# A change to a kernel

A Trainium2 kernel in raw Bass. Each change is traced through the code before it is run; then its result is given, and at the end why.

## The inputs

From the reference program:

~~~python
D_MODEL = 2048
BATCH = 1
SEQ = 256
DEPTH = 1
CHUNK = 64
HEAD_DIM = 64
N_HEADS_A = 16
N_HEADS_B = 16
N_KV_B = 4
A_LEFT_CHUNKS = 8
REL_CLIP = 128
B_WINDOW = 128
B_LEFT_CHUNKS = B_WINDOW // CHUNK - 1
T5_BUCKETS = 32
T5_MAX_DIST = 128
N_GROUPS = 4
EXPERTS_PER_GROUP = 8
D_EXPERT = 512
D_A = N_HEADS_A * HEAD_DIM
D_B = N_HEADS_B * HEAD_DIM
D_KV_B = N_KV_B * HEAD_DIM
D_MIX = D_A + D_B
D_IN = 3 * D_A + D_B + 2 * D_KV_B
ALPHA = (2 * DEPTH) ** 0.25
BETA = (8 * DEPTH) ** -0.25
LN_EPS = 1e-5
RMS_EPS = 1e-6
NEG = -1e30
kernel_name = "hymba_chunked_swa_hiermoe_deepnorm"
_drawn_inputs = setup_inputs
def setup_inputs(seed: int = 0) -> dict:
    key = jax.random.key(seed)
    ks = jax.random.split(key, 24)
    f32 = jnp.float32
    sd = D_MODEL ** -0.5
    nrm = lambda k, shape, scale: jax.random.normal(k, shape, f32) * scale
    x = nrm(ks[0], (BATCH, SEQ, D_MODEL), 1.0)
    w_q_a = nrm(ks[1], (DEPTH, D_MODEL, D_A), sd)
    w_k_a = nrm(ks[2], (DEPTH, D_MODEL, D_A), sd)
    w_v_a = nrm(ks[3], (DEPTH, D_MODEL, D_A), sd * BETA)
    w_q_b = nrm(ks[4], (DEPTH, D_MODEL, D_B), sd)
    w_k_b = nrm(ks[5], (DEPTH, D_MODEL, D_KV_B), sd)
    w_v_b = nrm(ks[6], (DEPTH, D_MODEL, D_KV_B), sd * BETA)
    w_in = jnp.concatenate([w_q_a, w_k_a, w_v_a, w_q_b, w_k_b, w_v_b], axis=-1)
    return {
        "x": x,
        "w_in": w_in,
        "rel_bias_a": nrm(ks[7], (DEPTH, N_HEADS_A, 2 * REL_CLIP + 1), 0.1),
        "sinks_b": nrm(ks[8], (DEPTH, N_HEADS_B), 0.5),
        "gain_a": 1.0 + nrm(ks[9], (DEPTH, D_A), 0.01),
        "gain_b": 1.0 + nrm(ks[10], (DEPTH, D_B), 0.01),
        "w_out": nrm(ks[11], (DEPTH, D_MIX, D_MODEL), BETA * D_MIX ** -0.5),
        "ln1_g": 1.0 + nrm(ks[12], (DEPTH, D_MODEL), 0.01),
        "ln1_b": nrm(ks[13], (DEPTH, D_MODEL), 0.01),
        "w_group": nrm(ks[14], (DEPTH, D_MODEL, N_GROUPS), sd),
        "b_group": nrm(ks[15], (DEPTH, N_GROUPS), 0.01),
        "w_router": nrm(ks[16], (DEPTH, D_MODEL, N_GROUPS * EXPERTS_PER_GROUP), sd),
        "b_router": nrm(ks[17], (DEPTH, N_GROUPS, EXPERTS_PER_GROUP), 0.01),
        "w_gate": nrm(ks[18], (DEPTH, N_GROUPS, EXPERTS_PER_GROUP, D_MODEL, D_EXPERT), BETA * sd),
        "w_up": nrm(ks[19], (DEPTH, N_GROUPS, EXPERTS_PER_GROUP, D_MODEL, D_EXPERT), BETA * sd),
        "w_down": nrm(ks[20], (DEPTH, N_GROUPS, EXPERTS_PER_GROUP, D_EXPERT, D_MODEL), BETA * D_EXPERT ** -0.5),
        "ln2_g": 1.0 + nrm(ks[21], (DEPTH, D_MODEL), 0.01),
        "ln2_b": nrm(ks[22], (DEPTH, D_MODEL), 0.01),
        "t5_bias": nrm(ks[23], (N_HEADS_B, T5_BUCKETS), 0.1),
    }
def setup_inputs(seed=0):
    import zlib
    import numpy as np
    out = dict(_drawn_inputs(seed))
    spreads = {}
    factors = {'sinks_b': 8.0,
     'gain_a': 93.867,
     'gain_b': 170.279,
     'ln1_g': 5.478,
     'ln1_b': 17.314,
     'b_group': 200.0,
     'b_router': 27.003,
     'ln2_g': 171.148,
     'ln2_b': 173.83}
    for name, (base, spread) in spreads.items():
        noise = np.random.default_rng([zlib.crc32(name.encode()), seed]).standard_normal(out[name].shape)
        drawn = base * np.exp(spread * noise) if base else spread * noise
        out[name] = __import__('jax').numpy.asarray(drawn.astype(out[name].dtype))
    for name, factor in factors.items():
        out[name] = (out[name] * factor).astype(out[name].dtype)
    return out
~~~

## The kernel

This version passes the check below. Parts that the changes do not touch are left out, as marked.

~~~python
import concourse.bass as bass
from concourse import mybir
from contextlib import ExitStack
import numpy as np
P = 128
CHUNK = 64
SEQ = 256
TILES = SEQ // P
D = 2048
KC = D // P
HALF = D // 2
HEADS = 32
HEADS_A = 16
HD = 64
# ... lines 15 to 17 left out
GROUPS = 4
EPG = 8
EXPERTS = GROUPS * EPG
FE = 512
FC = FE // P
ALPHA = 2.0 ** 0.25
# ... lines 24 to 26 left out
SLOTS = 4
UNIT = KC * 512
IN_UNITS = 9
OUT_UNITS = D // 512
# ... lines 31 to 37 stand in the diff
    def bucket(rel):
        nb = T5_BUCKETS // 2
        exact = nb // 2
        n = abs(rel)
        if n >= exact:
            scale = np.float32(np.log(T5_MAX_DIST / exact))
# ... lines 44 to 54 left out
def build(nc, x, w_in, rel_bias_a, sinks_b, gain_a, gain_b, w_out, ln1_g, ln1_b, w_group, b_group,
          w_router, b_router, w_gate, w_up, w_down, ln2_g, ln2_b, t5_bias, out):
    f32 = mybir.dt.float32
    i32 = mybir.dt.int32
    u32 = mybir.dt.uint32
    ALU = mybir.AluOpType
# ... lines 61 to 69 stand in the diff
            return ctx.enter_context(nc.sbuf_tensor(name, shape, dt))
        def sem(name):
            return ctx.enter_context(nc.semaphore(name))
        ring = sb("ring", [P, SLOTS, UNIT])
        reg_x = sb("reg_x", [P, 4096])
        reg_t = sb("reg_t", [P, 4096])
        reg_q = sb("reg_q", [P, 4096])
        reg_v = sb("reg_v", [P, 4608])
        work = sb("work", [P, 4, EXT])
        ident = sb("ident", [P, P])
        before = sb("before", [P, P])
        ones = sb("ones", [P, P])
        w_route = sb("w_route", [P, KC, GROUPS + EXPERTS])
        b_route = sb("b_route", [P, GROUPS + EXPERTS])
        gains = sb("gains", [P, KC])
        gain_rows = sb("gain_rows", [KC, P])
# ... lines 86 to 95 stand in the diff
        kA = reg_x[:, 0:2048].rearrange("p (c n) -> p c n", n=SEQ)
        kB = reg_x[:, 2048:3072].rearrange("p (v c n) -> p v c n", v=2, n=SEQ)
        xT = reg_t[:, :].rearrange("p (c n) -> p c n", n=SEQ)
        o_sb = reg_t[:, :].rearrange("p (t d) -> p t d", t=TILES)
# ... lines 100 to 102 left out
        v_sb = reg_v[:, 0:2560].rearrange("p (t d) -> p t d", t=TILES)
        bias = reg_v[:, 2560:4608].rearrange("p (b h k) -> p b h k", b=2, h=BIAS_GROUP)
# ... lines 105 to 118 stand in the diff
        consts_landed = sem("consts_landed")
        tables_landed = sem("tables_landed")
        ext_built = sem("ext_built")
# ... lines 122 to 130 stand in the diff
        consts_made = sem("consts_made")
        dve_step = sem("dve_step")
# ... lines 133 to 159 left out
        ln_var = sem("ln_var")
        ln_root = sem("ln_root")
# ... lines 162 to 168 stand in the diff
        logits = sem("logits")
        route_in = sem("route_in")
        route_exp = sem("route_exp")
        members = sem("members")
# ... lines 173 to 188 stand in the diff
        hT_ready = sem("hT_ready")
        exp_ready = sem("exp_ready")
# ... lines 191 to 202 stand in the diff
        win_v = w_in[0].rearrange("(c p) n -> p c n", p=P)
        wout_v = w_out[0].rearrange("(c p) n -> p c n", p=P)
# ... lines 205 to 208 left out
        out_v = out[0].rearrange("(t p) d -> p t d", p=P)
        fills = []
        for u in range(IN_UNITS):
# ... lines 212 to 214 left out
                fills += [(u, "k", 0), (u, "k", 1)] + [(u, "vb", t) for t in range(TILES)]
            else:
# ... lines 217 to 222 stand in the diff
        def moe_slot(s, m):
            return (MOE_UNIT0 + 3 * s + m) % SLOTS
# ... lines 225 to 227 left out
        at = [0]
        def scratch(n):
            v = wk[:, at[0]:at[0] + TILES * n].rearrange("p (t n) -> p t n", t=TILES)
            at[0] += TILES * n
            return v
        NR = GROUPS + EXPERTS
        lg = scratch(NR)
        tie_g, hot_g, dist_g = scratch(GROUPS), scratch(GROUPS), scratch(GROUPS)
        tie_e, hot1, hot2, e_sel, e_cut = (scratch(EPG) for _ in range(5))
# ... lines 237 to 255 stand in the diff
            return tiles(ap)[:, :, ::-1]
        def proj_out(n, scale_copy):
            u, kind, c = fills[n]
            bank = ps[:, n % PROJ_BANKS, :]
# ... lines 260 to 270 left out
        def layer_norm_act(act, a, which):
            for t in range(TILES):
                n = which * TILES + t
                act.wait_ge(ln_var, n + 1)
# ... lines 275 to 281 stand in the diff
        @block.sync
        def _(sp):
            sp.dma_start(x_sb, x_v).then_inc(x_landed, 16)
            for u in range(MOE_UNIT0):
                if u == SLOTS - 1:
                    sp.wait_ge(ext_stored, 16)
                if u >= SLOTS:
                    sp.wait_ge(unit_read, u - SLOTS + 1)
                src = win_v[:, :, u * 512:(u + 1) * 512] if u < IN_UNITS else \
                    wout_v[:, :, (u - IN_UNITS) * 512:(u - IN_UNITS + 1) * 512]
                sp.dma_start(slot_view(u, 512), src).then_inc(landed[u % SLOTS], 16)
            def expert_unit(e, s, m):
# ... lines 294 to 296 left out
                sp.dma_start(slot_view(slot, 2048 if m == 2 else 512), src).then_inc(landed[slot], 16)
            for s, m in ((0, 0), (0, 1), (0, 2), (1, 0)):
                sp.wait_ge(unit_read, MOE_UNIT0 + 3 * s + m - SLOTS + 1)
                expert_unit(s, s, m)
            sp.wait_ge(blocks_ready, 1)
            def later_expert(e, s):
                if s != 1 or not isinstance(e, int):
                    ends = sp.value_load(blocks[0:1, bass.ds(e + (EXPERTS - 1), 1)], min_val=1, max_val=64)
                    sp.wait_ge(y_filled, ends * 2)
                    expert_unit(e, s, 0)
                ends = sp.value_load(blocks[0:1, bass.ds(e + EXPERTS, 1)], min_val=1, max_val=64)
                sp.wait_ge(gate_filled, ends)
                expert_unit(e, s, 1)
                sp.wait_ge(up_filled, ends)
                expert_unit(e, s, 2)
            for s in (1, 2, 3):
                later_expert(s, s)
# ... lines 314 to 332 stand in the diff
                pool.wait_ge(pool_step, done[0])
            g.memset(ones[:, :], 1.0).then_inc(pool_step, 1)
            g.memset(ident[:, :], 0.0).then_inc(pool_step, 1)
            pool.wait_ge(pool_step, 2)
            g.affine_select(out=ident[:, :], in_=ident[:, :], compare_op=ALU.not_equal, fill=1.0, base=0,
                            pattern=[[-1, P]], channel_multiplier=1).then_inc(consts_made, 1)
# ... lines 339 to 352 stand in the diff
                    pool.wait_ge(rowmax, (grp - 1) * BIAS_GROUP)
                src = bass.AP(ext_dram, grp * BIAS_GROUP * EXT, [[1, P], [EXT, BIAS_GROUP], [1, SEQ]])
                pool.dma_start(bias[:, grp % 2], src).then_inc(bias_landed[grp % 2], 16)
                pool.wait_ge(bias_landed[grp % 2], 16 * (grp // 2 + 1))
                if grp * BIAS_GROUP >= HEADS_A:
                    step(g.memset(bias[:, grp % 2, :, 0:CHUNK], NEG))
# ... lines 359 to 407 stand in the diff
            done = [0]
            def step(ins):
                done[0] += 1
                ins.then_inc(act_step, 1)
                act.wait_ge(act_step, done[0])
# ... lines 413 to 439 left out
            for h in range(HEADS):
                w = h % 2
                act.wait_ge(rowmax, h + 1)
                if h >= HEADS_A:
                    a.activation(small[:, 8 + w:9 + w], sinks[:, h - HEADS_A:h - HEADS_A + 1], ACT.Exp,
                                 bias=small[:, 4 + 2 * w:5 + 2 * w]).then_inc(probs, 1)
                    a.activation(small[:, 10 + w:11 + w], sinks[:, h - HEADS_A:h - HEADS_A + 1], ACT.Exp,
                                 bias=small[:, 5 + 2 * w:6 + 2 * w]).then_inc(probs, 1)
                a.activation(work[:, w, 0:P], work[:, w, 0:P], ACT.Exp, bias=small[:, 4 + 2 * w:5 + 2 * w],
                             accum_out=small[:, 12 + 2 * w:13 + 2 * w]).then_inc(probs, 1)
                a.activation(work[:, w, P:EXT], work[:, w, P:EXT], ACT.Exp, bias=small[:, 5 + 2 * w:6 + 2 * w],
                             accum_out=small[:, 13 + 2 * w:14 + 2 * w]).then_inc(probs, 1)
            act.wait_ge(heads_norm, HEADS)
            act.dma_start(x_sb, x_v).then_inc(x_again, 16)
            act.dma_start(ln_gb[:, 0, :], ln1_g.broadcast_to([P, D])).then_inc(ln_landed, 16)
            act.dma_start(ln_gb[:, 1, :], ln1_b.broadcast_to([P, D])).then_inc(ln_landed, 16)
            for t in range(TILES):
                for gr in range(2):
                    a.activation(ps[:, 4 + 2 * gr:6 + 2 * gr, :],
                                 o_sb[:, t, gr * 1024:(gr + 1) * 1024].rearrange("p (b n) -> p b n", b=2), ACT.Square,
                                 accum_out=small[:, 20 + 2 * t + gr:21 + 2 * t + gr]).then_inc(sumsq, 1)
                    act.wait_ge(sumsq, 2 * t + gr + 1)
            act.wait_ge(mean_ready, 1)
            a.activation(small[:, 28:32], small[:, 24:28], ACT.Sqrt).then_inc(root_ready, 1)
            for n in range(1, KC // 2, 2):
                act.wait_ge(oT_filled, n + 1)
                for c in range(2):
                    ins = a.activation(tiles(oT[:, 2 * n + c, :]), reversed_tiles(ps[:, n % 4, c * SEQ:(c + 1) * SEQ]), ACT.Copy,
                                       scale=gains[:, 2 * n + c:2 * n + c + 1])
                ins.then_inc(oT_act, 1)
# ... lines 470 to 482 stand in the diff
            a.activation(dist_g, dist_g, ACT.Exp).then_inc(route_exp, 1)
# ... lines 484 to 506 stand in the diff
            v = nc.vector
            done = [0]
            def step(ins):
                done[0] += 1
                ins.then_inc(dve_step, 1)
                dve.wait_ge(dve_step, done[0])
# ... lines 513 to 525 left out
            for n in range(1, NF, 2):
                dve.wait_ge(proj_filled, n + 1)
                proj_out(n, lambda o, i, s: v.tensor_scalar(o, i, s, None, ALU.mult)).then_inc(proj_dve, 1)
# ... lines 529 to 535 stand in the diff
                dve.wait_ge(bias_masked, h // BIAS_GROUP + 1)
                if h >= 2:
                    dve.wait_ge(probsT, h - 1)
                bh = bias[:, h // BIAS_GROUP % 2, h % BIAS_GROUP, :]
# ... lines 540 to 546 left out
                if h < HEADS_A:
                    v.tensor_scalar(neg, small[:, 2 * w:2 * w + 2], -1.0, None, ALU.mult).then_inc(rowmax, 1)
                else:
                    v.tensor_scalar(neg, small[:, 2 * w:2 * w + 2], sinks[:, h - HEADS_A:h - HEADS_A + 1], -1.0,
                                    ALU.max, ALU.mult).then_inc(rowmax, 1)
            def after_exp(h):
# ... lines 553 to 559 left out
                v.tensor_copy(work[:, 2 + w, :], ps[:, T_BANK[w], 0:EXT]).then_inc(probsT_sb, 1)
            def after_pv(h):
                w = h % 2
                dve.wait_ge(heads_out, h + 1)
                for t in range(TILES):
                    ins = v.tensor_scalar(o_sb[:, t, h * HD:(h + 1) * HD], ps[:, O_BANK[w], t * HD:(t + 1) * HD],
# ... lines 566 to 582 left out
            for n in range(0, KC // 2, 2):
                dve.wait_ge(oT_filled, n + 1)
                for c in range(2):
                    ins = v.tensor_scalar(tiles(oT[:, 2 * n + c, :]), reversed_tiles(ps[:, n % 4, c * SEQ:(c + 1) * SEQ]),
                                          gains[:, 2 * n + c:2 * n + c + 1], None, ALU.mult)
                ins.then_inc(oT_dve, 1)
            dve.wait_ge(resid_scaled, 1)
            for u in range(OUT_UNITS):
                for t in range(TILES):
# ... lines 592 to 594 left out
                    v.tensor_tensor(z, ps[:, 4 + n % 4, :], z, ALU.add).then_inc(out_added, 1)
                    dve.wait_ge(out_added, n + 1)
                    step(v.bn_stats(stats[:, t, u, :], z))
            def layer_norm(which):
                for t in range(TILES):
# ... lines 600 to 602 left out
                    v.reciprocal(small[:, 38 + t:39 + t], small[:, 36 + t:37 + t]).then_inc(ln_var, 1)
                for t in range(TILES):
                    n = which * TILES + t
                    mv = small[:, 32 + 2 * t:34 + 2 * t]
                    dve.wait_ge(ln_root, n + 1)
                    v.scalar_tensor_tensor(out=small[:, 42 + t:43 + t], in0=mv[:, 0:1], scalar=-1.0,
                                           in1=small[:, 40 + t:41 + t], op0=ALU.mult, op1=ALU.mult).then_inc(ln_shift, 1)
# ... lines 610 to 617 stand in the diff
                dve.wait_ge(x1T_filled, n + 1)
                v.tensor_copy(x1T[:, 2 * n:2 * n + 2, :], ps[:, n % 4, :].rearrange("p (c n) -> p c n", n=SEQ)
                              ).then_inc(x1T_dve, 1)
            dve.wait_ge(consts_made, 3)
            def bc(col, n):
# ... lines 623 to 629 stand in the diff
            lgg = lg[:, :, 0:GROUPS]
            step(v.tensor_reduce(g_max, lgg, axis=AX, op=ALU.max))
            v.tensor_tensor(dist_g, lgg, bc(g_max, GROUPS), ALU.subtract).then_inc(route_in, 1)
# ... lines 633 to 655 left out
            for t in range(TILES):
                for hot, m in ((hot1, mem1), (hot2, mem2)):
                    ins = v.tensor_tensor(m[:, t, :].rearrange("p (g e) -> p g e", g=GROUPS),
# ... lines 659 to 661 left out
            v.tensor_tensor(mem, mem1, mem2, ALU.add).then_inc(members, 1)
            dve.wait_ge(route_exp, 2)
            step(v.tensor_reduce(g_sum, dist_g, axis=AX, op=ALU.add))
            step(v.reciprocal(g_prob, g_sum))
            step(v.tensor_scalar(denom, ratio, 1.0, None, ALU.add))
# ... lines 667 to 679 stand in the diff
            v.tensor_scalar(cc[:, 1:2], cnt, float(BLOCK), 1.0, ALU.is_gt, ALU.add)
            v.tensor_scalar(cc[:, 2:3], cnt, 2.0 * BLOCK, None, ALU.is_gt)
# ... lines 682 to 745 stand in the diff
            p = nc.tensor
            def turn(dst_bank, n, src, sem_, free_act, free_dve):
                if n >= 4:
                    pe.wait_ge(free_act if n % 2 else free_dve, (n - 4) // 2 + 1)
                for c in range(2):
                    for t in range(TILES):
                        ins = p.transpose(ps[:, dst_bank + n % 4, c * SEQ + t * P:c * SEQ + (t + 1) * P],
                                          src[:, t, (2 * n + c) * P:(2 * n + c + 1) * P], ident[:, :])
                ins.then_inc(sem_, 1)
            pe.wait_ge(consts_made, 3)
# ... lines 756 to 760 left out
            for n, (u, kind, c) in enumerate(fills):
# ... lines 762 to 766 left out
                bank = ps[:, n % PROJ_BANKS, :]
                for kc in range(KC):
                    st, sp_ = kc == 0, kc == KC - 1
                    if kind in ("qk", "k"):
                        ins = p.matmul(bank[:, 0:SEQ], w[:, kc, c * P:(c + 1) * P], xT[:, kc, :], start=st, stop=sp_)
                    elif kind == "v":
                        ins = p.matmul(bank, xT[:, kc, c * P:(c + 1) * P], w[:, kc, :], start=st, stop=sp_)
                    else:
                        ins = p.matmul(bank[:, 0:SEQ], xT[:, kc, c * P:(c + 1) * P], w[:, kc, 256:512], start=st, stop=sp_)
# ... lines 776 to 783 left out
            def qk(h):
                w, half = h % 2, 64 * (h % 2)
                rows = slice(half, half + 64)
# ... lines 787 to 825 left out
            for u in range(OUT_UNITS):
# ... lines 827 to 829 left out
                for t in range(TILES):
# ... lines 831 to 833 left out
                    for kc in range(KC):
                        ins = p.matmul(ps[:, 4 + n % 4, :], oT[:, kc, t * P:(t + 1) * P], w[:, kc, :],
                                       start=kc == 0, stop=kc == KC - 1)
                    ins.then_inc(out_filled, 1)
                p.matmul(ps[0:32, 0, 0:1], ident[:, 0:32], ident[:, 0:1], start=True, stop=True).then_inc(unit_read, 1)
            pe.wait_ge(x1_ready, TILES)
# ... lines 840 to 843 left out
            for t in range(TILES):
                for kc in range(KC):
                    ins = p.matmul(ps[:, 4, t * NR:(t + 1) * NR], x1T[:, kc, t * P:(t + 1) * P], w_route[:, kc, :],
                                   start=kc == 0, stop=kc == KC - 1)
            ins.then_inc(logits, 1)
# ... lines 849 to 853 left out
            p.matmul(ps[0:EXPERTS, 6, 0:1], mem[:, 1, :], ones[:, 0:1], start=False, stop=True).then_inc(ranks, 1)
            pe.wait_ge(block_cnt, 1)
            nbc = cnt_col[0:EXPERTS, 1, 0:1]
            p.matmul(ps[0:1, 7, 0:EXPERTS], nbc, ident[0:EXPERTS, 0:EXPERTS], start=True, stop=True)
# ... lines 858 to 864 stand in the diff
                    nb = pe.value_load(blocks[0:1, bass.ds(e, 1)], min_val=1, max_val=BLOCKS)
                    g0 = pe.value_load(blocks[0:1, bass.ds(e + EXPERTS, 1)], min_val=0, max_val=64)
# ... lines 867 to 880 stand in the diff
                                if m == 0 and c == 4:
                                    pe.wait_ge(xeT_act, n + 1)
                                for d_half in range(2):
                                    for f_half in range(2):
                                        ins = p.matmul(ps[f_half * BLOCK:(f_half + 1) * BLOCK, 2 + m, 0:SEQ],
                                                       xeT[:, c, d_half * BLOCK:(d_half + 1) * BLOCK],
                                                       w[:, d_half * 8 + c, f_half * SEQ:(f_half + 1) * SEQ],
                                                       start=c == 0 and d_half == 0, stop=c == 7 and d_half == 1)
# ... lines 889 to 900 stand in the diff
                                        ins = p.matmul(ps[d_half * BLOCK:(d_half + 1) * BLOCK, 4 + j, :],
                                                       hT[:, c, f_half * BLOCK:(f_half + 1) * BLOCK],
# ... lines 903 to 908 stand in the diff
    import numpy as _np
# ... lines 910 to 922 left out
~~~

## The check

Each version is built for the chip and then run in the instruction-level simulator with its race detector on. The run must end, and the outputs must be finite and agree with the reference within bounds. A version can fail by a data race, a semaphore race, a deadlock, NaN or inf, wrong values, a read of memory that it has not written, or a refusal by the build. The simulator fills memory that was never written with NaN and refuses most reads of bytes that still belong to an earlier tile.

## Change 1, to the kernel above

~~~diff
--- before.py
+++ after.py
@@ -31,7 +31,6 @@
 MOE_UNIT0 = IN_UNITS + OUT_UNITS
 BLOCK = 64
 BLOCKS = SEQ // BLOCK
-EMPTY = 1 << 20
 BIAS_GROUP = 4
 EXT = 384
 def t5_runs():
@@ -61,9 +60,6 @@
     ACT = mybir.ActivationFunctionType
     AX = mybir.AxisListType.X
     ext_dram = nc.dram_tensor("ext_dram", (HEADS, EXT), f32)
-    slot_dram = nc.dram_tensor("slot_dram", (BLOCK * EXPERTS * BLOCKS, 4), i32)
-    x1_dram = nc.dram_tensor("x1_dram", (2 * SEQ, HALF), f32)
-    pair_dram = nc.dram_tensor("pair_dram", (2 * 2 * SEQ, HALF), f32)
     ctx = ExitStack()
     with ctx:
         def sb(name, shape, dt=f32):
@@ -86,10 +82,11 @@
         sinks = sb("sinks", [P, HEADS_A])
         small = sb("small", [P, 64])
         stats = sb("stats", [P, TILES, OUT_UNITS, 6])
-        counts = sb("counts", [P, 56], i32)
-        gate_now = sb("gate_now", [P, 1])
-        idx_x = sb("idx_x", [P, 1], u32)
-        idx_y = sb("idx_y", [P, 1], u32)
+        counts = sb("counts", [P, EPG + SEQ], i32)
+        pick_rank = sb("pick_rank", [P, TILES])
+        pick_gate = sb("pick_gate", [P, TILES])
+        pick = sb("pick", [P, TILES, BLOCK])
+        place = sb("place", [P, TILES, 2, BLOCK])
         blocks = sb("blocks", [1, 2 * EXPERTS], i32)
         ps = ctx.enter_context(nc.psum_tensor("ps", [P, 8, 512], f32))
         x_sb = reg_x[:, :].rearrange("p (t d) -> p t d", t=TILES)
@@ -105,14 +102,15 @@
         ln_gb = reg_v[:, 0:4096].rearrange("p (w d) -> p w d", w=2)
         ext_sb = ring[0:HEADS_A, SLOTS - 1, 0:2 * EXT].rearrange("p (a n) -> p a n", a=2)
         tab_sb = ring[0:HEADS_A, SLOTS - 1, 1024:1024 + T5_BUCKETS]
-        xg = reg_t[:, 0:HALF]
-        ye = reg_t[:, HALF:D]
-        xeT = reg_q[:, 0:1024].rearrange("p (c n) -> p c n", n=P)
-        hT = reg_q[:, 1024:1280].rearrange("p (c n) -> p c n", n=P)
-        silu = reg_q[:, 2560:3840].rearrange("p (s n) -> p s n", n=SEQ)
-        slots_f = reg_q[:, 1536:1536 + 4 * EXPERTS * BLOCKS]
-        slots_tab = slots_f.bitcast(i32).rearrange("p (c w) -> p c w", w=4)
-        slots_gate = slots_f.rearrange("p (c w) -> p c w", w=4)
+        placeT = w_route[:, :, :].rearrange("p c n -> p (c n)")[:, 0:TILES * P].rearrange("p (t n) -> p t n", t=TILES)
+        acc = reg_t[:, :].rearrange("p (t d) -> p t d", t=TILES)
+        xg = reg_q[:, 0:1024]
+        ye = reg_q[:, 1024:2048]
+        xeT = reg_q[:, 2048:3072].rearrange("p (c n) -> p c n", n=P)
+        hT = reg_q[:, 3072:3328].rearrange("p (c n) -> p c n", n=P)
+        silu = reg_q[:, 3328:4096].rearrange("p (s n) -> p s n", n=SEQ)
+        slot_no = reg_v[:, 4096:4352]
+        slot_now = reg_v[:, 4352:4416]
         x_landed = sem("x_landed")
         x_again = sem("x_again")
         landed = [sem(f"landed{s}") for s in range(SLOTS)]
@@ -122,9 +120,6 @@
         ext_stored = sem("ext_stored")
         bias_landed = [sem(f"bias_landed{b}") for b in range(2)]
         bias_masked = sem("bias_masked")
-        xg_cleared = sem("xg_cleared")
-        outputs_taken = sem("outputs_taken")
-        gate_copied = sem("gate_copied")
         gains_turned = sem("gains_turned")
         kb_swapped = sem("kb_swapped")
         pool_step = sem("pool_step")
@@ -162,7 +157,6 @@
         ln_shift = sem("ln_shift")
         ln_normed = sem("ln_normed")
         x1_ready = sem("x1_ready")
-        x1_stored = sem("x1_stored")
         x1T_filled = sem("x1T_filled")
         x1T_act = sem("x1T_act")
         x1T_dve = sem("x1T_dve")
@@ -173,16 +167,21 @@
         ranks = sem("ranks")
         block_cnt = sem("block_cnt")
         block_sums = sem("block_sums")
-        slot_init = sem("slot_init")
-        slot_rows = sem("slot_rows")
-        slot_sent = sem("slot_sent")
-        slots_landed = sem("slots_landed")
         blocks_ready = sem("blocks_ready")
-        xg_gathered = sem("xg_gathered")
+        route_ready = sem("route_ready")
+        pick_step = sem("pick_step")
+        picked = sem("picked")
+        place_turned = sem("place_turned")
+        placeT_ready = sem("placeT_ready")
+        xg_filled = sem("xg_filled")
+        xg_dve = sem("xg_dve")
+        xg_act = sem("xg_act")
         xg_turned = sem("xg_turned")
+        ye_ready = sem("ye_ready")
+        sum_filled = sem("sum_filled")
+        sum_added = sem("sum_added")
         xeT_dve = sem("xeT_dve")
         xeT_act = sem("xeT_act")
-        slots_ready = sem("slots_ready")
         gate_filled = sem("gate_filled")
         up_filled = sem("up_filled")
         h_turned = sem("h_turned")
@@ -191,12 +190,6 @@
         silu_step = sem("silu_step")
         h_ready = sem("h_ready")
         y_filled = sem("y_filled")
-        y_dve = sem("y_dve")
-        y_act = sem("y_act")
-        idx_copied = sem("idx_copied")
-        scattered = sem("scattered")
-        last_scatter = sem("last_scatter")
-        pairs_landed = sem("pairs_landed")
         y_final = sem("y_final")
         out_stored = sem("out_stored")
         block = ctx.enter_context(nc.Block())
@@ -217,6 +210,7 @@
                 fills += [(u, "qk", c) for c in range(4)]
         NF = len(fills)
         PROJ_BANKS = 4
+        SUM_BANK = (0, 6, 2, 4)
         S_BANK, T_BANK, O_BANK = (4, 5), (6, 2), (7, 3)
         def slot_view(u, n):
             return ring[:, u % SLOTS, :].rearrange("p (c n) -> p c n", n=n)
@@ -237,19 +231,12 @@
         prod = scratch(EXPERTS)
         mem1, mem2, mem = (scratch(EXPERTS) for _ in range(3))
         descend = scratch(EPG)
-        iota_e = scratch(EXPERTS)
         rank = scratch(EXPERTS)
         (g_max, g_tie, g_sum, g_prob, m1, m2, tie1, diff, ratio, denom, w1, w2) = (scratch(1) for _ in range(12))
-        pos, ex_id, over, row_f = (scratch(2) for _ in range(4))
-        over2 = scratch(2)
-        row_i = scratch(2)
-        vals_f = scratch(8)
+        rank_of = scratch(EXPERTS)
+        gate_of = scratch(EXPERTS)
         cnt_col = scratch(4)
-        tok_f = scratch(1)
         assert at[0] <= 4 * EXT
-        x1T_read_done = logits
-        def route_rows(t, k):
-            return row_i[:, t, k:k + 1].bitcast(u32), vals_f[:, t, 4 * k:4 * k + 4].bitcast(i32)
         def tiles(ap):
             return ap.rearrange("p (t n) -> p t n", t=TILES)
         def reversed_tiles(ap):
@@ -275,7 +262,8 @@
                 a.activation(small[:, 40 + t:41 + t], small[:, 38 + t:39 + t], ACT.Sqrt).then_inc(ln_root, 1)
                 act.wait_ge(ln_root, n + 1)
                 act.wait_ge(ln_shift, n + 1)
-                a.activation(x_sb[:, t, :], x_sb[:, t, :], ACT.Identity, bias=small[:, 42 + t:43 + t],
+                z = (acc if which else x_sb)[:, t, :]
+                a.activation(z, z, ACT.Identity, bias=small[:, 42 + t:43 + t],
                              scale=small[:, 40 + t:41 + t]).then_inc(ln_normed, 1)
         def probs_count(h):
             return 2 * (h + 1) + 2 * max(0, h + 1 - HEADS_A)
@@ -314,19 +302,14 @@
             with sp.Fori(1, EXPERTS // 4) as i:
                 for s in range(4):
                     later_expert(i * 4 + s, s)
-            sp.wait_ge(last_scatter, 16)
-            for t in range(TILES):
-                sp.dma_start(ring[:, t, 0:2 * D],
-                             pair_dram.ap()[t * 4 * P:(t + 1) * 4 * P, :].rearrange("(p k) d -> p (k d)", k=4)
-                             ).then_inc(pairs_landed, 16)
             for t in range(TILES):
                 sp.wait_ge(y_final, t + 1)
-                sp.dma_start(out_v[:, t, :], x_sb[:, t, :]).then_inc(out_stored, 16)
+                sp.dma_start(out_v[:, t, :], acc[:, t, :]).then_inc(out_stored, 16)
             sp.wait_ge(out_stored, 16 * TILES)
         @block.gpsimd
         def _(pool):
             g = nc.gpsimd
-            done = [3]
+            done = [2]
             def step(ins):
                 done[0] += 1
                 ins.then_inc(pool_step, 1)
@@ -339,14 +322,8 @@
             g.affine_select(out=before[:, :], in_=ones[:, :], compare_op=ALU.is_ge, fill=0.0, base=-1,
                             pattern=[[1, P]], channel_multiplier=-1).then_inc(consts_made, 1)
             g.iota(counts[:, 0:EPG], pattern=[[-1, EPG]], base=EPG, channel_multiplier=0)
-            g.iota(counts[:, EPG:EPG + EXPERTS], pattern=[[1, EXPERTS]], base=0, channel_multiplier=0)
-            g.iota(counts[:, 48:50], pattern=[[2 * P, TILES]], base=0, channel_multiplier=2)
-            g.iota(counts[:, 50:54], pattern=[[4 * P, TILES], [2, 2]], base=0, channel_multiplier=4
+            g.iota(counts[:, EPG:EPG + SEQ], pattern=[[1, SEQ]], base=0, channel_multiplier=0
                    ).then_inc(consts_made, 1)
-            g.memset(work[0:BLOCK, 0:2, 0:256].bitcast(i32), EMPTY).then_inc(pool_step, 1)
-            pool.wait_ge(pool_step, 3)
-            slot_rows_v = slot_dram.ap().rearrange("(s h c) w -> s h (c w)", s=BLOCK, h=2)
-            pool.dma_start(slot_rows_v, work[0:BLOCK, 0:2, 0:256].bitcast(i32)).then_inc(slot_init, 16)
             pool.wait_ge(ext_stored, 16)
             for grp in range(HEADS // BIAS_GROUP):
                 if grp >= 2:
@@ -359,49 +336,27 @@
                     step(g.memset(bias[0:CHUNK, grp % 2, :, CHUNK:P], NEG))
                 g.memset(bias[CHUNK:P, grp % 2, :, 3 * CHUNK:SEQ], NEG).then_inc(bias_masked, 1)
                 pool.wait_ge(bias_masked, grp + 1)
-            pool.wait_ge(slot_init, 16)
-            pool.wait_ge(slot_rows, 1)
-            for t in range(TILES):
-                for k in range(2):
-                    rows, vals = route_rows(t, k)
-                    g.indirect_dma_start(slot_dram.ap(), bass.IndirectOffsetOnAxis(ap=rows, axis=0), vals, None,
-                                         bounds_check=BLOCK * EXPERTS * BLOCKS - 1, oob_is_err=False
-                                         ).then_inc(slot_sent, 16)
-            pool.wait_ge(slot_sent, 16 * TILES * 2)
-            pool.wait_ge(x1T_read_done, 1)
-            for half in range(2):
-                pool.dma_start(slots_tab[half * BLOCK:(half + 1) * BLOCK],
-                               slot_dram.ap().rearrange("(s c) w -> s c w", s=BLOCK)).then_inc(slots_landed, 16)
-            pool.wait_ge(slots_ready, 1)
             pool.wait_ge(blocks_ready, 1)
-            g.memset(idx_y[:, :], EMPTY).then_inc(idx_copied, 1)
-            pool.wait_ge(x1_stored, 16 * TILES)
-            pool.wait_ge(xg_cleared, 1)
             with pool.Fori(0, EXPERTS) as e:
                 nb = pool.value_load(blocks[0:1, bass.ds(e, 1)], min_val=1, max_val=BLOCKS)
                 g0 = pool.value_load(blocks[0:1, bass.ds(e + EXPERTS, 1)], min_val=0, max_val=64)
                 with pool.Fori(0, nb) as b:
                     n = g0 + b
-                    pool.wait_ge(xg_turned, n * 2 + 2)
-                    pool.wait_ge(slots_ready, 1)
-                    g.tensor_copy(idx_x[:, :].bitcast(i32), slots_tab[:, bass.ds(e * BLOCKS + b, 1), 0]).then_inc(idx_copied, 1)
-                    pool.wait_ge(x1_stored, 16 * TILES)
-                    pool.wait_ge(idx_copied, n * 2 + 2)
-                    g.indirect_dma_start(xg, None, x1_dram.ap(), bass.IndirectOffsetOnAxis(ap=idx_x[:, 0:1], axis=0),
-                                         bounds_check=2 * SEQ - 1, oob_is_err=False).then_inc(xg_gathered, 16)
-                    pool.wait_ge(idx_copied, 1)
-                    pool.wait_ge(y_dve, n * 2 + 2)
-                    pool.wait_ge(y_act, n * 2 + 2)
-                    g.indirect_dma_start(pair_dram.ap(), bass.IndirectOffsetOnAxis(ap=idx_y[:, 0:1], axis=0), ye, None,
-                                         bounds_check=4 * SEQ - 1, oob_is_err=False).then_inc(scattered, 16)
-                    pool.wait_ge(scattered, n * 16 + 16)
-                    pool.wait_ge(slots_ready, 1)
-                    g.tensor_copy(idx_y[:, :].bitcast(i32), slots_tab[:, bass.ds(e * BLOCKS + b, 1), 1]).then_inc(idx_copied, 1)
-                    pool.wait_ge(idx_copied, n * 2 + 3)
-            pool.wait_ge(outputs_taken, 2)
-            g.indirect_dma_start(pair_dram.ap(), bass.IndirectOffsetOnAxis(ap=idx_y[:, 0:1], axis=0), ye, None,
-                                 bounds_check=4 * SEQ - 1, oob_is_err=False).then_inc(last_scatter, 16)
-            pool.wait_ge(last_scatter, 16)
+                    pool.wait_ge(place_turned, n + 1)
+                    pool.wait_ge(xg_filled, n * 2 + 2)
+                    pool.wait_ge(route_ready, 1)
+                    g.tensor_copy(slot_now, slot_no[:, bass.ds(b * BLOCK, BLOCK)])
+                    g.tensor_copy(pick_rank[:, :], rank_of[:, :, bass.ds(e, 1)].rearrange("p t a -> p (t a)"))
+                    g.tensor_copy(pick_gate[:, :], gate_of[:, :, bass.ds(e, 1)].rearrange("p t a -> p (t a)")
+                                  ).then_inc(pick_step, 1)
+                    pool.wait_ge(pick_step, n + 1)
+                    for t in range(TILES):
+                        g.tensor_scalar(pick[:, t, :], slot_now, pick_rank[:, t:t + 1], None, ALU.is_equal)
+                        for half in range(2):
+                            ins = g.tensor_scalar(place[:, t, half, :], slot_now, pick_rank[:, t:t + 1],
+                                                  pick_gate[:, t:t + 1], ALU.is_equal, ALU.mult)
+                    ins.then_inc(picked, 1)
+                    pool.wait_ge(picked, n + 1)
         @block.scalar
         def _(act):
             a = nc.scalar
@@ -470,13 +425,11 @@
             act.wait_ge(x_again, 16)
             a.mul(reg_x[:, :], reg_x[:, :], ALPHA).then_inc(resid_scaled, 1)
             layer_norm_act(act, a, 0)
-            for t in range(TILES):
-                act.wait_ge(x1_ready, t + 1)
-                act.dma_start(x1_dram.ap().rearrange("(t p h) d -> p t (h d)", p=P, h=2)[:, t, :], x_sb[:, t, :]).then_inc(x1_stored, 16)
             for n in range(1, KC // 2, 2):
                 act.wait_ge(x1T_filled, n + 1)
                 a.copy(x1T[:, 2 * n:2 * n + 2, :], ps[:, n % 4, :].rearrange("p (c n) -> p c n", n=SEQ)
                        ).then_inc(x1T_act, 1)
+            act.wait_ge(x1_ready, TILES)
             act.dma_start(ln_gb[:, 0, :], ln2_g.broadcast_to([P, D])).then_inc(ln2_landed, 16)
             act.dma_start(ln_gb[:, 1, :], ln2_b.broadcast_to([P, D])).then_inc(ln2_landed, 16)
             act.wait_ge(route_in, 1)
@@ -484,23 +437,20 @@
             act.wait_ge(route_in, 2)
             a.activation(ratio, diff, ACT.Exp).then_inc(route_exp, 1)
             act.wait_ge(blocks_ready, 1)
-            act.wait_ge(slots_ready, 1)
             with act.Fori(0, EXPERTS) as e:
                 nb = act.value_load(blocks[0:1, bass.ds(e, 1)], min_val=1, max_val=BLOCKS)
                 g0 = act.value_load(blocks[0:1, bass.ds(e + EXPERTS, 1)], min_val=0, max_val=64)
                 with act.Fori(0, nb) as b:
                     n = g0 + b
-                    act.wait_ge(y_act, n * 2 + 2)
-                    act.wait_ge(xg_turned, n * 2 + 4)
-                    a.copy(xeT[:, 4:8, :], ps[:, 1, :].rearrange("p (c n) -> p c n", n=P)).then_inc(xeT_act, 1)
-                    a.copy(gate_now[:, :], slots_gate[:, bass.ds(e * BLOCKS + b, 1), 2]).then_inc(gate_copied, 1)
+                    act.wait_ge(xg_filled, n * 2 + 4)
+                    a.copy(xg[:, 512:1024], ps[:, 1, :]).then_inc(xg_act, 1)
+                    act.wait_ge(xg_turned, n * 2 + 2)
+                    a.copy(xeT[:, 4:8, :], ps[:, 7, :].rearrange("p (c n) -> p c n", n=P)).then_inc(xeT_act, 1)
                     act.wait_ge(gate_filled, n + 1)
                     a.activation(silu[:, 0, :], ps[:, 2, 0:SEQ], ACT.Exp, scale=-1.0).then_inc(exp_ready, 1)
-                    act.wait_ge(gate_copied, n + 1)
-                    act.wait_ge(scattered, n * 16 + 16)
-                    act.wait_ge(y_filled, n * 2 + 2)
-                    a.activation(ye[:, 512:1024], ps[:, 5, :], ACT.Copy, scale=gate_now[:, :]).then_inc(y_act, 2)
-            a.copy(small[:, 44:45], small[:, 40:41]).then_inc(outputs_taken, 1)
+                    for j in range(2):
+                        act.wait_ge(y_filled, n * 2 + (j + 1))
+                        a.copy(ye[:, j * 512:(j + 1) * 512], ps[:, 4 + j, :]).then_inc(ye_ready, 1)
             layer_norm_act(act, a, 1)
         @block.vector
         def _(dve):
@@ -529,7 +479,6 @@
             dve.wait_ge(consts_landed, 16 * 7)
             dve.wait_ge(gains_turned, 1)
             v.tensor_copy(gains[:, :], ps[:, 0, 0:KC])
-            dve.wait_ge(slot_init, 16)
             def after_scores(h):
                 w = h % 2
                 dve.wait_ge(scores, h + 1)
@@ -610,8 +559,9 @@
                 dve.wait_ge(ln2_landed if which else ln_landed, 32)
                 for t in range(TILES):
                     dve.wait_ge(ln_normed, which * TILES + t + 1)
-                    step(v.tensor_tensor(x_sb[:, t, :], x_sb[:, t, :], ln_gb[:, 0, :], ALU.mult))
-                    v.tensor_tensor(x_sb[:, t, :], x_sb[:, t, :], ln_gb[:, 1, :], ALU.add
+                    z = (acc if which else x_sb)[:, t, :]
+                    step(v.tensor_tensor(z, z, ln_gb[:, 0, :], ALU.mult))
+                    v.tensor_tensor(z, z, ln_gb[:, 1, :], ALU.add
                                     ).then_inc(y_final if which else x1_ready, 1)
             layer_norm(0)
             for n in range(0, KC // 2, 2):
@@ -623,7 +573,7 @@
                 return col.broadcast_to([P, TILES, n])
             for t in range(TILES):
                 v.tensor_copy(descend[:, t, :], counts[:, 0:EPG])
-                v.tensor_copy(iota_e[:, t, :], counts[:, EPG:EPG + EXPERTS])
+            v.tensor_copy(slot_no, counts[:, EPG:EPG + SEQ])
             dve.wait_ge(logits, 1)
             step(v.tensor_tensor(lg, ps[:, 4, 0:TILES * NR].rearrange("p (t n) -> p t n", t=TILES),
                                  b_route[:, :].rearrange("p (a n) -> p a n", a=1).broadcast_to([P, TILES, NR]), ALU.add))
@@ -667,13 +617,9 @@
             step(v.reciprocal(denom, denom))
             step(v.tensor_tensor(w1, denom, g_prob, ALU.mult))
             step(v.tensor_tensor(w2, w1, ratio, ALU.mult))
-            v.tensor_copy(vals_f[:, :, 2:3], w1)
-            v.tensor_copy(vals_f[:, :, 6:7], w2)
-            for t in range(TILES):
-                for k in range(2):
-                    v.tensor_copy(vals_f[:, t, 4 * k:4 * k + 1].bitcast(i32), counts[:, 48 + t:49 + t])
-                    v.tensor_copy(vals_f[:, t, 4 * k + 1:4 * k + 2].bitcast(i32), counts[:, 50 + 2 * t + k:51 + 2 * t + k])
-                    v.memset(vals_f[:, t, 4 * k + 3:4 * k + 4], 0.0)
+            step(v.tensor_tensor(gate_of, mem1, bc(w1, EXPERTS), ALU.mult))
+            step(v.tensor_tensor(prod, mem2, bc(w2, EXPERTS), ALU.mult))
+            step(v.tensor_tensor(gate_of, gate_of, prod, ALU.add))
             dve.wait_ge(ranks, 1)
             cnt = ps[0:EXPERTS, 6, 0:1]
             cc = cnt_col[0:EXPERTS, :, :].rearrange("p t n -> p (t n)")
@@ -682,64 +628,49 @@
             step(v.tensor_scalar(cc[:, 3:4], cnt, 3.0 * BLOCK, None, ALU.is_gt))
             step(v.tensor_tensor(cc[:, 2:3], cc[:, 2:3], cc[:, 3:4], ALU.add))
             v.tensor_tensor(cc[:, 4:5], cc[:, 1:2], cc[:, 2:3], ALU.add).then_inc(block_cnt, 1)
-            step(v.tensor_copy(rank, ps[:, 5, 0:TILES * EXPERTS].rearrange("p (t n) -> p t n", t=TILES)))
-            for k, m in enumerate((mem1, mem2)):
-                step(v.tensor_tensor(prod, m, rank, ALU.mult))
-                step(v.tensor_reduce(pos[:, :, k:k + 1], prod, axis=AX, op=ALU.add))
-                step(v.tensor_tensor(prod, m, iota_e, ALU.mult))
-                step(v.tensor_reduce(ex_id[:, :, k:k + 1], prod, axis=AX, op=ALU.add))
-            step(v.tensor_scalar(over, pos, float(BLOCK), None, ALU.is_ge))
-            for lim in (2.0 * BLOCK, 3.0 * BLOCK):
-                step(v.tensor_scalar(over2, pos, lim, None, ALU.is_ge))
-                step(v.tensor_tensor(over, over, over2, ALU.add))
-            cols = EXPERTS * BLOCKS
-            step(v.tensor_scalar(row_f, pos, float(cols), None, ALU.mult))
-            step(v.tensor_scalar(over, over, 1.0 - BLOCK * cols, None, ALU.mult))
-            step(v.tensor_tensor(row_f, row_f, over, ALU.add))
-            step(v.tensor_scalar(ex_id, ex_id, float(BLOCKS), None, ALU.mult))
-            step(v.tensor_tensor(row_f, row_f, ex_id, ALU.add))
-            v.tensor_copy(row_i.bitcast(i32), row_f).then_inc(slot_rows, 1)
+            step(v.tensor_scalar(rank, ps[:, 5, 0:TILES * EXPERTS].rearrange("p (t n) -> p t n", t=TILES), 1.0, None, ALU.add))
+            step(v.tensor_tensor(rank_of, mem, rank, ALU.mult))
+            v.tensor_scalar(rank_of, rank_of, -1.0, None, ALU.add).then_inc(route_ready, 1)
             dve.wait_ge(block_sums, 1)
             v.tensor_copy(blocks[0:1, :], ps[0:1, 7, 0:2 * EXPERTS]).then_inc(blocks_ready, 1)
-            v.memset(xg, 0.0).then_inc(xg_cleared, 1)
-            v.memset(ye[:, 0:512], 0.0).then_inc(y_dve, 2)
-            v.memset(ye[:, 512:1024], 0.0).then_inc(y_act, 2)
-            dve.wait_ge(slots_landed, 32)
-            v.tensor_scalar(slots_tab[BLOCK:P, :, 0:2], slots_tab[BLOCK:P, :, 0:2], 1, None, ALU.add
-                            ).then_inc(slots_ready, 1)
-            dve.wait_ge(slots_ready, 1)
+            v.tensor_scalar(reg_t[:, :], reg_x[:, :], ALPHA, None, ALU.mult).then_inc(sum_added, 4)
+            dve.wait_ge(sum_added, 4)
             dve.wait_ge(blocks_ready, 1)
             with dve.Fori(0, EXPERTS) as e:
                 nb = dve.value_load(blocks[0:1, bass.ds(e, 1)], min_val=1, max_val=BLOCKS)
                 g0 = dve.value_load(blocks[0:1, bass.ds(e + EXPERTS, 1)], min_val=0, max_val=64)
                 with dve.Fori(0, nb) as b:
                     n = g0 + b
-                    dve.wait_ge(xg_turned, n * 2 + 3)
-                    v.tensor_copy(xeT[:, 0:4, :], ps[:, 0, :].rearrange("p (c n) -> p c n", n=P)).then_inc(xeT_dve, 1)
+                    dve.wait_ge(xg_filled, n * 2 + 3)
+                    v.tensor_copy(xg[:, 0:512], ps[:, 0, :]).then_inc(xg_dve, 1)
+                    dve.wait_ge(xg_turned, n * 2 + 1)
+                    v.tensor_copy(xeT[:, 0:4, :], ps[:, 6, :].rearrange("p (c n) -> p c n", n=P)).then_inc(xeT_dve, 1)
+                    dve.wait_ge(place_turned, n + 2)
+                    v.tensor_copy(placeT[:, :, :], ps[:, 3, 0:TILES * P].rearrange("p (t n) -> p t n", n=P)
+                                  ).then_inc(placeT_ready, 1)
                     dve.wait_ge(exp_ready, n + 1)
-                    v.tensor_scalar(silu[:, 1, :], silu[:, 0, :], 1.0, None, ALU.add).then_inc(silu_step, 1)
+                    v.tensor_scalar(silu[:, 0, :], silu[:, 0, :], 1.0, None, ALU.add).then_inc(silu_step, 1)
                     dve.wait_ge(silu_step, n * 3 + 1)
-                    v.reciprocal(silu[:, 2, :], silu[:, 1, :]).then_inc(silu_step, 1)
+                    v.reciprocal(silu[:, 0, :], silu[:, 0, :]).then_inc(silu_step, 1)
                     dve.wait_ge(silu_step, n * 3 + 2)
-                    v.tensor_tensor(silu[:, 3, :], ps[:, 2, 0:SEQ], silu[:, 2, :], ALU.mult).then_inc(silu_step, 1)
+                    v.tensor_tensor(silu[:, 1, :], ps[:, 2, 0:SEQ], silu[:, 0, :], ALU.mult).then_inc(silu_step, 1)
                     dve.wait_ge(silu_step, n * 3 + 3)
                     dve.wait_ge(up_filled, n + 1)
-                    v.tensor_tensor(silu[:, 4, :], ps[:, 3, 0:SEQ], silu[:, 3, :], ALU.mult).then_inc(h_ready, 1)
+                    v.tensor_tensor(silu[:, 2, :], ps[:, 3, 0:SEQ], silu[:, 1, :], ALU.mult).then_inc(h_ready, 1)
                     dve.wait_ge(h_turned, n + 1)
-                    v.tensor_copy(hT, ps[:, 0, 0:SEQ].rearrange("p (c n) -> p c n", n=P)).then_inc(hT_ready, 1)
-                    dve.wait_ge(scattered, n * 16 + 16)
-                    dve.wait_ge(y_filled, n * 2 + 1)
-                    v.tensor_scalar(ye[:, 0:512], ps[:, 4, :],
-                                    slots_gate[:, bass.ds(e * BLOCKS + b, 1), 2], None, ALU.mult).then_inc(y_dve, 2)
-            v.memset(small[:, 45:46], 0.0).then_inc(outputs_taken, 1)
-            dve.wait_ge(pairs_landed, 32)
-            for t in range(TILES):
-                first, second = ring[:, t, 0:D], ring[:, t, D:2 * D]
-                step(v.tensor_tensor(first, first, second, ALU.add))
-                step(v.scalar_tensor_tensor(out=x_sb[:, t, :], in0=x_sb[:, t, :], scalar=ALPHA, in1=first,
-                                            op0=ALU.mult, op1=ALU.add))
+                    v.tensor_copy(hT, ps[:, 6, 0:SEQ].rearrange("p (c n) -> p c n", n=P)).then_inc(hT_ready, 1)
+                    for j in range(2):
+                        for t in range(TILES):
+                            dve.wait_ge(sum_filled, n * 4 + (2 * j + t + 1))
+                            for half in range(2):
+                                z = acc[:, t, half * HALF + j * 512:half * HALF + (j + 1) * 512]
+                                ins = v.tensor_tensor(z, ps[:, SUM_BANK[2 * j + t] + half, :], z, ALU.add)
+                            ins.then_inc(sum_added, 1)
+                    dve.wait_ge(sum_added, n * 4 + 8)
+            for t in range(TILES):
                 for u in range(OUT_UNITS):
-                    step(v.bn_stats(stats[:, t, u, :], x_sb[:, t, u * 512:(u + 1) * 512]))
+                    ins = v.bn_stats(stats[:, t, u, :], acc[:, t, u * 512:(u + 1) * 512])
+            step(ins)
             layer_norm(1)
         @block.tensor
         def _(pe):
@@ -858,7 +789,8 @@
             p.matmul(ps[0:1, 7, EXPERTS:2 * EXPERTS], nbc, before[0:EXPERTS, 0:EXPERTS], start=True, stop=True
                      ).then_inc(block_sums, 1)
             pe.wait_ge(blocks_ready, 1)
-            pe.sem_inc(xg_turned, 2)
+            pe.sem_inc(xg_filled, 2)
+            pe.sem_inc(place_turned, 1)
             with pe.Fori(0, EXPERTS // 4) as i:
                 for s in range(4):
                     e = i * 4 + s
@@ -867,14 +799,30 @@
                     wg, wu, wd = (slot_view(moe_slot(s, m), 2048 if m == 2 else 512) for m in range(3))
                     with pe.Fori(0, nb) as b:
                         n = g0 + b
-                        pe.wait_ge(xg_gathered, n * 16 + 16)
+                        pe.wait_ge(picked, n + 1)
+                        pe.wait_ge(sum_added, n * 4 + 1)
+                        for j in range(2):
+                            for t in range(TILES):
+                                for half in range(2):
+                                    d0 = half * HALF + j * 512
+                                    ins = p.matmul(ps[half * BLOCK:(half + 1) * BLOCK, j, :], pick[:, t, :],
+                                                   x_sb[:, t, d0:d0 + 512], start=t == 0, stop=t == TILES - 1)
+                            ins.then_inc(xg_filled, 1)
+                        pe.wait_ge(sum_added, n * 4 + 3)
+                        for t in range(TILES):
+                            ins = p.transpose(ps[:, 3, t * P:(t + 1) * P], place[:, t, :, :].rearrange("p h n -> p (h n)"),
+                                              ident[:, :])
+                        ins.then_inc(place_turned, 1)
                         for bank in range(2):
+                            pe.wait_ge(xg_act if bank else xg_dve, n + 1)
                             for c in range(4):
-                                ins = p.transpose(ps[:, bank, c * P:(c + 1) * P],
+                                ins = p.transpose(ps[:, 6 + bank, c * P:(c + 1) * P],
                                                   xg[:, (bank * 4 + c) * P:(bank * 4 + c + 1) * P], ident[:, :])
                             ins.then_inc(xg_turned, 1)
                         for m, w, filled in ((0, wg, gate_filled), (1, wu, up_filled)):
                             pe.wait_ge(landed[moe_slot(s, m)], moe_landed(i, s, m))
+                            if m == 1:
+                                pe.wait_ge(placeT_ready, n + 1)
                             for c in range(8):
                                 if m == 0 and c == 0:
                                     pe.wait_ge(xeT_dve, n + 1)
@@ -889,12 +837,12 @@
                             ins.then_inc(filled, 1)
                         pe.wait_ge(h_ready, n + 1)
                         for c in range(2):
-                            ins = p.transpose(ps[:, 0, c * P:(c + 1) * P], silu[:, 4, c * P:(c + 1) * P], ident[:, :])
+                            ins = p.transpose(ps[:, 6, c * P:(c + 1) * P], silu[:, 2, c * P:(c + 1) * P], ident[:, :])
                         ins.then_inc(h_turned, 1)
                         pe.wait_ge(landed[moe_slot(s, 2)], moe_landed(i, s, 2))
                         pe.wait_ge(hT_ready, n + 1)
                         for j in range(2):
-                            pe.wait_ge(y_act if j else y_dve, n * 2 + 2)
+                            pe.wait_ge(sum_added, n * 4 + 4)
                             for f_half in range(2):
                                 for c in range(2):
                                     for d_half in range(2):
@@ -903,6 +851,14 @@
                                                        wd[:, f_half * 2 + c, d_half * HALF + j * 512:d_half * HALF + (j + 1) * 512],
                                                        start=f_half == 0 and c == 0, stop=f_half == 1 and c == 1)
                             ins.then_inc(y_filled, 1)
+                        for j in range(2):
+                            pe.wait_ge(ye_ready, n * 2 + (j + 1))
+                            for t in range(TILES):
+                                for half in range(2):
+                                    rows = slice(half * BLOCK, (half + 1) * BLOCK)
+                                    ins = p.matmul(ps[:, SUM_BANK[2 * j + t] + half, :], placeT[rows, t, :],
+                                                   ye[rows, j * 512:(j + 1) * 512], start=True, stop=True)
+                                ins.then_inc(sum_filled, 1)
 _INS = ["x", "w_in", "rel_bias_a", "sinks_b", "gain_a", "gain_b", "w_out", "ln1_g", "ln1_b", "w_group", "b_group",
         "w_router", "b_router", "w_gate", "w_up", "w_down", "ln2_g", "ln2_b", "t5_bias"]
 def kernel(**inputs):
~~~

### Trace

1. Hunks in order.
- `EMPTY` and the three DRAM scratch tensors removed.
- SBUF: `counts` grows to 264 i32; new `pick_rank`, `pick_gate`, `pick` [P,2,64], `place` [P,2,2,64].
- Views: `placeT` over `w_route`; `acc` over `reg_t`; `xg`, `ye`, `xeT`, `hT`, `silu` fill `reg_q` 0:4096; `slot_no`, `slot_now` in `reg_v` 4096:4416.
- Semaphores: gather/scatter ones removed; `route_ready`, `pick_step`, `picked`, `place_turned`, `placeT_ready`, `xg_filled`, `xg_dve`, `xg_act`, `ye_ready`, `sum_filled`, `sum_added` added.
- `SUM_BANK = (0, 6, 2, 4)`; scratch `rank_of`, `gate_of`.
- Second layer norm and the output store use `acc`.
- Pool: `done = [2]`, new iota, loop builds `pick` and `place`.
- ACT, DVE and PE loops rewritten: gather matmuls into banks 0,1; `place` transposed into bank 3; `xg` transposed into banks 6,7; sum matmuls into all eight banks.

2. Constants. `done = [2]` matches the two memsets on `pool_step` once the `EMPTY` memset is gone. `consts_made` still counts ident, before, last iota = 3. Scratch drops 32+8+2+2+8+1 columns and gains 64; the growth is small. `placeT` needs 256 of 576 floats.

3. Start of the loop. PE does `sem_inc(xg_filled, 2)` and `sem_inc(place_turned, 1)`. Pool at n=0 waits `place_turned` ≥1 and `xg_filled` ≥2: met. At n=1 it waits 2 and 4, i.e. block 0's transposes and gathers, the readers of `place` and `pick`. `pick_step` and `picked` rise by one a block. `sum_added` starts at 4 and gains 4 a block. PE at block n waits 4n+1, 4n+3, 4n+4, all reached by DVE's block n−1. No cycle appears.

4. PSUM reuse across blocks. Does block n overwrite a bank DVE still adds from? Sum index k=0 uses banks 0,1, k=1 banks 6,7, k=2 banks 2,3, k=3 banks 4,5. In block n−1, add k brings `sum_added` to 4(n−1)+4+k+1 = 4n+k+1. For n=1: 5, 6, 7, 8. Gathers into 0,1 wait 4n+1 = 5 (k=0). The `place` transpose into bank 3 waits 7 (k=2), which also covers 6,7 and the gate matmul into bank 2. Down matmuls into 4,5 wait 8. All four match. For n=0 the wait of 1 is met only by the +4 jump, issued on DVE after its reads of banks 5, 6, 7.

5. Bank reuse within a block. Up into bank 3 waits `placeT_ready`. The h transpose into bank 6 follows the `xeT_dve` wait. Sums into 6,7 follow `hT_ready` and `xeT_act`; into 2,3 follow `h_ready`; into 0,1 follow `xg_dve`/`xg_act`. k=3 writes banks 4,5 after `ye_ready` ≥ 2n+2, so both ACT copies are complete. `ye` is rewritten after `y_filled`, which PE raises after the previous block's sums; the Trainium skill's "TensorE: Matmul & The Clock Gate" states matmuls finish in program order.

6. The sum matmuls themselves. The innermost loop issues, with no wait between, half 0 (rows 0:64) and half 1 (rows 64:128): different row tiles, but banks `SUM_BANK+0` and `+1`, so that pair is apart. Does any bank get two row tiles? Each bank is written by one sum matmul per block. The earlier writer is a full-row instruction. For bank 4 and 5 the down matmuls are separated by the `ye_ready` wait. For banks 0,1 of the next block the `sum_added` wait separates them. No collision here. Gathers: two groups per bank on partitions 0:64 and 64:128, different quadrants, so both `start` flags are independent.

7. Is `acc` free when DVE writes it? `x1T` is defined in left-out lines. Its readers are the logits matmuls, and DVE passed `wait_ge(logits, 1)`. If `x1T` lies in `reg_q`, the first writes of `xg` also follow `logits` through PE's `xg_filled`. `placeT` overwrites `w_route` after the same wait. `reg_x` is read after DVE's own `x1_ready` writes; PE waited `x1_ready`, and DVE waited on `x1T_filled`, so the chain exists.

8. `slot_no`. DVE writes it with `v.tensor_copy(slot_no, counts[...])`, no increment, into `reg_v` 4096:4352, part of `bias` buffer 1 (2560+1024=3584 to 4608). Pool's memsets there were waited on via `bias_masked`; DVE's bias reads precede many waited steps. Pool reads it after `route_ready`, a later DVE instruction, with waited steps between. `gate_of` is stepped. `rank_of` carries `route_ready`. The `ln2` DMA covers only 0:4096.

9. Pool loop neighbours. `g.tensor_copy(slot_now, ...)` and `g.tensor_copy(pick_rank...)` carry no increment; only the third copy raises `pick_step`, then `pool.wait_ge(pick_step, n + 1)`. Each core handles its own 16 partitions in FIFO order and completion needs all eight cores, per the "GPSIMD Engine Reference"; writer and reader share partitions. Likewise `picked` sits on the last of six. The unchanged iotas signal `consts_made` in that manner on the same in-order cores. Rewrites next block follow `wait_ge(picked, n + 1)`. Operands are all SBUF, legal for Pool. The register-offset sources of `pick_rank` and `pick_gate` are wrapped by `rearrange("p t a -> p (t a)")` with a of size 1: a stride-32 view; whether the builder accepts it on a dynamic slice is not printed.

10. In-place same-engine chains on DVE. `silu[:,0]` ops are separated by `silu_step` waits. Does ACT's Exp into `silu[:,0]` at block n+1 overrun DVE's read? It waits `gate_filled`, after PE's `h_ready` wait for block n. `acc` adds: four disjoint regions per block, closed by `wait_ge(sum_added, n*4+8)`. `bn_stats` ×8 end with one `step`; DVE's queue is in order.

11. ACT and DVE on one bank? In the copies into `xg` and `xeT`, DVE reads 0, 6, ACT 1, 7; DVE's sum adds read 1 and 7 too, after ACT and then PE. Bank 2: ACT's Exp precedes DVE's read through `exp_ready`. Banks 4,5: ACT reads, then PE, then DVE. DVE waits `place_turned` ≥ n+2, `xg_turned` ≥ 2n+1; ACT 2n+2: counts agree with no pre-increment.

12. Removed waits. `slot_init` guarded `work`, no longer written by Pool. The `x1_ready` wait guarded the `ln2` DMA over `ln_gb`; it is restored as `act.wait_ge(x1_ready, TILES)`. ACT's wait on `y_act` guarded ACT's own writes; `xeT` rewrite now follows `xg_turned`, after the previous gate/up matmuls.

13. Values. `rank_of = mem*(rank+1) − 1` is −1 for non-members, so no slot matches. `pick[tok, slot]` gathers both d halves into the old `xg` layout. `placeT` rows h*64+slot carry the gate for both halves, matching `ye` rows. Empty slots give zero rows; all of banks 0,1 is written. Exp of −gate stays finite as before. `acc = ALPHA*x1 + Σ gate·y`.

14. Weighing. No certain fault emerges. The riskiest new access is the sum matmul into banks 4,5 that ACT reads, closed by `pe.wait_ge(ye_ready, n * 2 + (j + 1))` at j=1, and next block by `sum_added` ≥ 4n+4. Residual risk lies in the unsignalled Pool copies and the dynamic views at build. The version is expected to pass.

Verdict before the run: it passes the check (chance of passing: 62 in 100).

### Result

The version failed with a data race.

~~~text
RaceCondition: Serialization hazard (Pool instruction with Q7 core 4 writing SBUF partitions 64-79 then Pool instruction with Q7 core 0 writing SBUF partitions 64-79): the earlier instruction is Pool instruction #11 and engine Pool is only synchronized with Pool instructions through #6 when the current instruction issues; two Q7 cores both reading, or both writing, the same 16 SBUF partitions at the same time can corrupt data and hang the Pool engine (seen on trn2 hardware). Make the Pool engine wait for the earlier instruction's completion before it issues the current one.
Earlier instruction:
I-330 :  PL Iota out=[dt.int32@counts_set+8:[[264, 128], [1, 256]]] pattern=[[1, 256]] base=0 channel_multiplier=0  update:S[consts_made]++1
Current instruction:
I-334 :  PL Memset wait:S[bias_landed0]>=16 out=[dt.float32@reg_v_set+297664:[[4608, 64], [256, 4], [1, 64]]] mode=Const constant=4048155338  update:S[bias_masked]++1
~~~

## Trying a fix

The message names Pool instruction #11, the `Iota` of 256 columns into `counts`, and the later `Memset` on `bias[CHUNK:P, grp % 2, ...]`. Cores count from an operand's start partition: the iota starts at 0, so core 4 writes 64-79; the memset starts at 64, so core 0 writes 64-79. Its `bias_landed0` >= 16 places it in group 0. Pool has waited only through #6: `ext_stored` and `bias_landed` say nothing of the iota, and nothing on Pool waits for `consts_made`. The change removed the `EMPTY` memset behind the iotas and its `pool.wait_ge(pool_step, 3)`, which had covered them. The repair can supply a Pool wait on the last iota before group 0. `consts_made` already counts it as the third increment. The printed expert loop's compute operands start at partition 0, and each printed bias memset is waited on.

~~~diff
--- before.py
+++ after.py
@@ -325,4 +325,5 @@
             g.iota(counts[:, EPG:EPG + SEQ], pattern=[[1, SEQ]], base=0, channel_multiplier=0
                    ).then_inc(consts_made, 1)
+            pool.wait_ge(consts_made, 3)
             pool.wait_ge(ext_stored, 16)
             for grp in range(HEADS // BIAS_GROUP):
~~~

The wait needs all three `consts_made` increments, the last from the wide iota, so both iotas and the second `affine_select` finish before any bias memset issues. All three come from earlier Pool instructions, so no cycle arises; the count and `done = [2]` stay as they are, and no space is used. The run stopped in bias group 0, so the rewritten expert loop is still unproved in the simulator. Its waits recount correctly, which favours a pass. Chance of passing: 77 in 100.

The patched version passed the check.

The run confirms that waiting for the iotas' completion before the first bias memset removes the report and that the rewritten loops agree with the reference; the patched version was not run on a chip. The patch cures the fault with real order and keeps the whole change. It gives up only the overlap of the iotas with group 0's bias DMA, which the same wait now holds back. The printed code shows no other place to mend.

## Why change 1 failed

The rule that decides the case comes from the message: two Q7 cores may not both write, or both read, one group of 16 partitions without a completion wait, even where the tensors differ. The waits on `ext_stored` and `bias_landed` are for DMA completions and order no earlier Pool compute instruction. In the kernel before the change, the `EMPTY` memset's increment and the Pool's wait for it stood between the iotas and this same memset.

The Trainium skill's "GPSIMD Engine Reference" agrees that consecutive Pool instructions are no barrier between cores. On trn2 the overlap has been seen to corrupt data and hang the engine, as the message says; whether the two cores meet depends on timing, and the failing version was not run on a chip.

The trace in hindsight. Step 12 listed removed waits, but of Pool's deleted block it named only "`slot_init` guarded `work`". It missed `pool.wait_ge(pool_step, 3)`, deleted in the same block. Step 2 saw that block go but checked only that "`done = [2]` matches the two memsets". It did not ask what else the wait ordered.

No step visited the pair of the iota and the group 0 memset. Apart from one sentence on the iotas, step 9 looked only at the loop, where every operand starts at partition 0. Its "each core handles its own 16 partitions" is false as a fixed map: it holds only between instructions that start on the same partition. Its "unchanged iotas" is false too, since the signalling iota was rewritten.

Step 10's "four disjoint regions" are eight, two per `sum_added` increment. Step 11's "no pre-increment" holds for `xg_turned` only: `place_turned` ≥ n+2 counts the `pe.sem_inc(place_turned, 1)` that step 3 names. The trace named no second fault; the unsignalled Pool copies and the dynamic views that it flagged as risks also stand in the patched version, which passed.

To carry over. When a change deletes a Pool instruction together with Pool's wait on its own semaphore, find the Pool compute instructions that become neighbours and compare their start partitions.
